# A change to a kernel

A Trainium2 kernel in Tile. Each change is traced through the code before it is run; then its result is given, and at the end why.

## The inputs

From the reference program:

~~~python
D_MODEL = 1024
BATCH = 1
SEQ = 512
DEPTH = 1
SB_HEADS = 8
SB_HEAD_DIM = 64
SB_WIDTH = SB_HEADS * SB_HEAD_DIM
SB_BLOCK = 128
POOL_WINDOWS = (2, 4, 8, 16)
POOL_GROUPS = 4
POOL_GROUP_DIM = 64
POOL_WIDTH = POOL_GROUPS * POOL_GROUP_DIM
GM_GROUPS = 4
GM_GROUP_DIM = 64
GM_WIDTH = GM_GROUPS * GM_GROUP_DIM
GM_CHUNK = 128
N_BRANCH = 3
D_FF = 4 * D_MODEL
RMS_EPS = 1e-6
IN_SIZES = (SB_WIDTH, SB_WIDTH, SB_WIDTH, POOL_WIDTH, GM_WIDTH, GM_WIDTH, N_BRANCH * D_MODEL)
D_IN = sum(IN_SIZES)
IN_SPLITS = tuple(int(s) for s in np.cumsum(IN_SIZES)[:-1])
kernel_name = "hybrid_stickbreak_pool_gmlp_block"
_drawn_inputs = setup_inputs
def setup_inputs(seed: int = 0) -> dict:
    key = jax.random.key(seed)
    ks = jax.random.split(key, 18)
    def nrm(k, shape, scale):
        return jax.random.normal(k, shape, jnp.float32) * scale
    def gain(k, shape):
        return 1.0 + 0.05 * jax.random.normal(k, shape, jnp.float32)
    return {
        "x": nrm(ks[0], (BATCH, SEQ, D_MODEL), 1.0),
        "w_in": nrm(ks[1], (DEPTH, D_MODEL, D_IN), D_MODEL ** -0.5),
        "w_pool": nrm(ks[2], (DEPTH, POOL_GROUPS, POOL_GROUP_DIM, POOL_GROUP_DIM), POOL_GROUP_DIM ** -0.5),
        "pool_scale": gain(ks[3], (DEPTH, POOL_WIDTH)),
        "gm_gain": gain(ks[4], (DEPTH, GM_WIDTH)),
        "w_spatial": nrm(ks[5], (DEPTH, GM_GROUPS, GM_CHUNK, GM_CHUNK), GM_CHUNK ** -0.5),
        "b_spatial": gain(ks[6], (DEPTH, GM_GROUPS, GM_CHUNK)),
        "w_br_sb": nrm(ks[7], (DEPTH, SB_WIDTH, D_MODEL), SB_WIDTH ** -0.5),
        "w_br_pool": nrm(ks[8], (DEPTH, POOL_WIDTH, D_MODEL), POOL_WIDTH ** -0.5),
        "w_br_gm": nrm(ks[9], (DEPTH, GM_WIDTH, D_MODEL), GM_WIDTH ** -0.5),
        "w_out": nrm(ks[10], (DEPTH, D_MODEL, D_MODEL), D_MODEL ** -0.5),
        "g_mix_pre": gain(ks[11], (DEPTH, D_MODEL)),
        "g_mix_post": gain(ks[12], (DEPTH, D_MODEL)),
        "g_ff_pre": gain(ks[13], (DEPTH, D_MODEL)),
        "g_ff_post": gain(ks[14], (DEPTH, D_MODEL)),
        "w_ff_in": nrm(ks[15], (DEPTH, D_MODEL, D_FF), D_MODEL ** -0.5),
        "w_ff_out": nrm(ks[16], (DEPTH, D_FF, D_MODEL), D_FF ** -0.5),
    }
def setup_inputs(seed=0):
    import zlib
    import numpy as np
    out = dict(_drawn_inputs(seed))
    spreads = {}
    factors = {'gm_gain': 4.758, 'b_spatial': 3.078}
    for name, (base, spread) in spreads.items():
        noise = np.random.default_rng([zlib.crc32(name.encode()), seed]).standard_normal(out[name].shape)
        drawn = base * np.exp(spread * noise) if base else spread * noise
        out[name] = __import__('jax').numpy.asarray(drawn.astype(out[name].dtype))
    for name, factor in factors.items():
        out[name] = (out[name] * factor).astype(out[name].dtype)
    return out
~~~

## The kernel

This version passes the check below.

~~~python
from contextlib import ExitStack
from itertools import chain
import concourse.bass as bass
import concourse.tile as tile
from concourse import mybir
from concourse._compat import with_exitstack
from concourse.masks import make_identity
F32 = mybir.dt.float32
F32R = mybir.dt.float32r
BF16 = mybir.dt.bfloat16
I32 = mybir.dt.int32
AF = mybir.ActivationFunctionType
ALU = mybir.AluOpType
PSUM = bass.MemoryType.PSUM
P = 128
T = 512
D = 1024
NT = T // P
KD = D // P
HEADS = 8
DH = 64
FF = 4096
EPS = 1e-6
GELU_C = 0.044715
GELU_S = 1.5957691216057308
C_Q, C_K, C_V, C_P, C_U, C_GV, C_G = 0, 512, 1024, 1536, 1792, 2048, 2304
CHUNK = 1024
AHEAD = 3
ORDERED = True
NO_SYNC = mybir.DependencyInfo(mybir.DependencyClass.NoSync, mybir.DependencyReason.DATA)
RAW, HL = 3, 6
FILLS = (2, 1, 2, 6)
WARM = 13
V_ORDER = [("x", 0), ("w",), (0, 0), ("x", 1), ("w",), (0, 1), (1, 0), (1, 1), ("w",), (0, 2), (1, 2),
           ("x", 2), (2, 0), (2, 1), (2, 2), ("w",), (0, 3), (1, 3), (2, 3), ("x", 3), (3, 0), (3, 1),
           (3, 2), (3, 3)]
@with_exitstack
def trunk_layer(ctx: ExitStack, tc: tile.TileContext, x, w_in, w_pool, pool_scale, gm_gain,
                w_spatial, b_spatial, w_br_sb, w_br_pool, w_br_gm, w_out, g_mix_pre,
                g_mix_post, g_ff_pre, g_ff_post, w_ff_in, w_ff_out, out):
    nc = tc.nc
    x2 = x[0]
    o2 = out[0]
    cst = ctx.enter_context(tc.tile_pool(name="cst", bufs=1))
    wp = ctx.enter_context(tc.tile_pool(name="wp", bufs=1))
    sb = ctx.enter_context(tc.tile_pool(name="sb", bufs=1))
    sm = ctx.enter_context(tc.tile_pool(name="sm", bufs=4))
    RINGS = {"main": 18, "out": 16, "tmp": 12, "nb": 2, "be": 2, "a": 4}
    def slot(ring, name, dt=F32):
        return sb.tile([P, T], dt, name=name, tag=ring, bufs=RINGS[ring])
    last = []
    def pe(op, *args, **kw):
        i = op(*args, **kw).ins
        if ORDERED and last:
            tc.add_manual_dep(i, last[0].name, NO_SYNC, reason="order of the program")
        last[:] = [i]
    w_in_k = w_in[0].rearrange("(k p) n -> p k n", p=P)
    w_out_k = w_out[0].rearrange("(k p) n -> p k n", p=P)
    ff_in_k = w_ff_in[0].rearrange("(k p) n -> p k n", p=P)
    ff_out_k = w_ff_out[0].rearrange("(k p) n -> p k n", p=P)
    br_sb_k = w_br_sb[0].rearrange("(k p) n -> p k n", p=P)
    br_pool_k = w_br_pool[0].rearrange("(k p) n -> p k n", p=P)
    br_gm_k = w_br_gm[0].rearrange("(k p) n -> p k n", p=P)
    plan = []
    def plan_cols(w, c0, n=256):
        first = len(plan)
        for k in range(0, w.shape[1], CHUNK // n):
            plan.append([w[:, k:k + CHUNK // n, c0:c0 + n]])
        return range(first, len(plan))
    use = {}
    use["v"] = plan_cols(w_in_k, C_V, 512)
    def plan_qk(hp):
        for n, w0 in (("q", C_Q), ("k", C_K)):
            plan.append([w_in_k[:, :, w0 + hp * P:w0 + hp * P + P]])
            use[n, hp] = range(len(plan) - 1, len(plan))
    plan_qk(0)
    plan_qk(1)
    use["u"] = plan_cols(w_in_k, C_U)
    plan_qk(2)
    use["gv"] = plan_cols(w_in_k, C_GV)
    plan_qk(3)
    use["p"] = plan_cols(w_in_k, C_P)
    PARTS = 2
    def plan_part(dd):
        for b in (1, 2):
            use["g", b, dd] = plan_cols(w_in_k, C_G + b * D + dd * 256)
        use["br", dd] = range(len(plan), len(plan) + 1)
        plan.append([br_pool_k[:, :, dd * 256:dd * 256 + 256],
                     br_gm_k[:, :, dd * 256:dd * 256 + 256]])
    for dd in range(PARTS):
        plan_part(dd)
    for dd in range(KD // 2):
        if dd >= PARTS:
            plan_part(dd)
        use["g", 0, dd] = plan_cols(w_in_k, C_G + dd * 256)
        use["sb", dd] = range(len(plan), len(plan) + 1)
        plan.append([br_sb_k[:, :, dd * 256:dd * 256 + 256]])
    for hf in range(2):
        use["wo", hf] = plan_cols(w_out_k, hf * 512, 512)
    NB = 4
    FT = FF // P // NB
    for b in range(NB):
        for f in range(0, FT, 2):
            use["f1", b, f] = plan_cols(ff_in_k, (b * FT + f) * P)
        for hf in range(2):
            use["f2", b, hf] = plan_cols(ff_out_k[:, b * FT:(b + 1) * FT, :], hf * 512, 512)
    loaded, made = [], []
    def load_chunk():
        raw = wp.tile([P, CHUNK], F32, name="raw", bufs=RAW)
        at = 0
        for v in plan[len(loaded)]:
            _, a, b = v.shape
            nc.sync.dma_start(raw[:, at:at + a * b].rearrange("p (a b) -> p a b", a=a), v)
            at += a * b
        loaded.append(raw)
    def split_chunk():
        raw = loaded[len(made)]
        hi = wp.tile([P, CHUNK], F32R, name="whi", bufs=HL)
        lo = wp.tile([P, CHUNK], F32R, name="wlo", bufs=HL)
        nc.scalar.copy(hi, raw)
        nc.vector.tensor_sub(lo, raw, hi.bitcast(F32))
        at = 0
        outs = []
        for v in plan[len(made)]:
            _, a, b = v.shape
            outs.append(tuple(t[:, at:at + a * b].rearrange("p (a b) -> p a b", a=a)
                              for t in (hi, lo)))
            at += a * b
        made.append(outs)
        if len(loaded) < len(plan):
            load_chunk()
    class Weights:
        def __init__(self, key, part=0, keep=True):
            self.chunks, self.part, self.keep = use[key], part, keep
            self.tiles = [(i, k) for i in self.chunks
                          for k in range(plan[i][part].shape[1])]
        def __len__(self):
            return len(self.tiles)
        def __getitem__(self, k):
            i, j = self.tiles[k]
            live = self.chunks.start if self.keep else i
            while len(made) < min(len(plan), i + 1 + AHEAD, live + HL):
                split_chunk()
            h, l = made[i][self.part]
            return h[:, j, :], l[:, j, :]
    def split(src, hi, lo, scale=None):
        if scale is None:
            nc.scalar.copy(hi, src)
            nc.vector.tensor_sub(lo, src, hi.bitcast(F32))
        else:
            nc.scalar.activation(hi, src, AF.Copy, scale=scale)
            nc.vector.scalar_tensor_tensor(lo, src, scale, hi.bitcast(F32), ALU.mult,
                                           ALU.subtract)
    def mm3(ps, left, right, first, last):
        (lh, ll), (rh, rl) = left, right
        pe(nc.tensor.matmul, ps, lhsT=lh, rhs=rh, start=first, stop=False)
        pe(nc.tensor.matmul, ps, lhsT=lh, rhs=rl, start=False, stop=False)
        pe(nc.tensor.matmul, ps, lhsT=ll, rhs=rh, start=False, stop=last)
    def cut(pair, s):
        return pair[0][:, s], pair[1][:, s]
    def rstd(ssq, n, name):
        v = sm.tile([P, 1], F32, name=name + "v")
        nc.vector.tensor_scalar(v, ssq, 1.0 / n, EPS, ALU.mult, ALU.add)
        r = sm.tile([P, 1], F32, name=name + "r")
        nc.gpsimd.tensor_tensor(r, v, mhalf, ALU.pow)
        return r
    def rstd2(two, name):
        s = sm.tile([P, 1], F32, name=name + "s")
        nc.vector.tensor_add(s, two[:, 0:1], two[:, 1:2])
        return rstd(s, D, name)
    def square_sum(src, acc):
        nc.scalar.activation(slot("tmp", "junk"), src, AF.Square, accum_out=acc)
    def norm(xt, gain):
        two = sm.tile([P, 2], F32, name="n2")
        for g in range(2):
            square_sum(xt[g], two[:, g:g + 1])
        r = rstd2(two, "n")
        hn = []
        for g in range(2):
            hn.append(slot("tmp", "hn"))
            nc.vector.scalar_tensor_tensor(hn[g], xt[g], r, gain[g], ALU.mult, ALU.mult)
        return hn
    def transpose_to(hn, hT, t, banks):
        for g in range(2):
            pt = banks(g).rearrange("p (j t) -> p j t", j=4)
            for j in range(4):
                pe(nc.tensor.transpose, pt[:, j, :], hn[g][:, j * P:(j + 1) * P], ident)
            ks, ts_ = slice(4 * g, 4 * g + 4), slice(t * P, (t + 1) * P)
            split(pt, hT[0][:, ks, ts_], hT[1][:, ks, ts_])
    def load_x(t, ring):
        xt = [slot(ring, "xt") for _ in range(2)]
        for g in range(2):
            nc.sync.dma_start(xt[g], x2[t * P:(t + 1) * P, g * T:(g + 1) * T])
        return xt
    def bcast_row(src, tiles):
        for g, t in enumerate(tiles):
            n = t.shape[1]
            nc.sync.dma_start(
                t, src[g * n:(g + 1) * n].rearrange("(o n) -> o n", o=1).broadcast_to([P, n]))
        return tiles
    psum = ctx.enter_context(tc.tile_pool(name="psum", bufs=1, space=PSUM))
    def bank(tag, name, dt=F32):
        return psum.tile([P, T], dt, name=name, tag=tag,
                         bufs={"mm": 3, "z": 2, "tr": 2, "av": 1}[tag])
    xts = [load_x(0, "out")]
    grow = [slot("nb", "grow") for _ in range(2)]
    for g in range(2):
        nc.vector.memset(grow[g], 0.0)
        nc.sync.dma_start(grow[g][:1, :], g_mix_pre[:, g * T:(g + 1) * T])
    load_chunk()
    load_chunk()
    xts.append(load_x(1, "out"))
    load_chunk()
    xts.append(load_x(2, "out"))
    xts.append(load_x(3, "out"))
    warm = slot("a", "warm").bitcast(BF16)[:, :T]
    nc.vector.memset(warm, 0.0)
    wps = bank("av", "warm")
    for _ in range(WARM):
        pe(nc.tensor.matmul, wps, lhsT=warm[:, :P], rhs=warm, start=True, stop=True)
    ident = cst.tile([P, P], F32, name="ident")
    make_identity(nc, ident)
    mhalf = cst.tile([P, 1], F32, name="mhalf")
    nc.gpsimd.memset(mhalf, -0.5)
    ones = slot("be", "ones")[:, :P]
    nc.vector.memset(ones, 1.0)
    zeros = cst.tile([P, 1], F32, name="zeros")
    nc.gpsimd.memset(zeros, 0.0)
    def act_pair():
        return tuple(sb.tile([P, KD, T], F32R, name=f"hT{n}", tag=f"hT{n}", bufs=1)
                     for n in range(2))
    if True:
        gpre = [bank("tr", "gpre") for _ in range(2)]
        for g in range(2):
            pe(nc.tensor.matmul, gpre[g], lhsT=ones, rhs=grow[g], start=True, stop=True)
        hT = act_pair()
        def h_at(k, ts_=slice(0, T)):
            return hT[0][:, k, ts_], hT[1][:, k, ts_]
        wv = Weights("v")
        vT = [None] * NT
        psv = [None] * NT
        def v_part(t, c):
            if c == 0:
                psv[t] = bank("mm", "psv")
            for k in range(2 * c, 2 * c + 2):
                mm3(psv[t], h_at(k, slice(t * P, (t + 1) * P)), wv[k], k == 0, k == KD - 1)
            if c == len(use["v"]) - 1:
                vT[t] = [slot("main", "v", F32R).rearrange("p (h a d) -> p h a d", h=4, a=2)
                         for _ in range(2)]
                for g in range(2):
                    split(psv[t][:, g * 256:(g + 1) * 256].rearrange("p (h d) -> p h d", h=4),
                          vT[t][g][:, :, 0, :], vT[t][g][:, :, 1, :])
        def norm_tile(t):
            transpose_to(norm(xts[t], gpre), hT, t, lambda g: bank("z", "trx"))
        for step in V_ORDER:
            if step[0] == "x":
                norm_tile(step[1])
            elif step[0] == "w":
                split_chunk()
            else:
                v_part(*step)
        def proj(wk, c):
            ps = bank("mm", "psc")
            for k in range(KD):
                mm3(ps, cut(wk[k], slice(c, c + P)), h_at(k), k == 0, k == KD - 1)
                yield
            return ps
        oT = [None] * 4
        qk = [None] * 4
        HALF = (slice(0, DH), slice(DH, P))
        def qk_pair(hp):
            up, dn = HALF
            ps = yield from proj(Weights(("q", hp)), 0)
            xq = [slot("main", "xq", F32R) for _ in range(2)]
            ql = slot("tmp", "ql", F32R)
            nc.scalar.copy(xq[0], ps)
            nc.vector.tensor_sub(ql, ps, xq[0].bitcast(F32))
            nc.scalar.copy(xq[1][dn, :], ps[dn, :])
            nc.scalar.copy(xq[0][dn, :], ql[up, :])
            nc.scalar.copy(xq[1][up, :], ql[dn, :])
            ps = yield from proj(Weights(("k", hp)), 0)
            kh = [slot("main", "kh", F32R) for _ in range(2)]
            kl = slot("main", "kl", F32R)
            nc.scalar.copy(kh[0], ps)
            nc.vector.tensor_sub(kl, ps, kh[0].bitcast(F32))
            nc.scalar.copy(kh[1][up, :], ps[dn, :])
            nc.scalar.copy(kh[1][dn, :], ps[dn, :])
            nc.scalar.copy(kh[0][dn, :], ps[up, :])
            qk[hp] = xq, kh, kl
        def stick_scores(hp, i):
            xq, kh, kl = qk[hp]
            n = (i + 1) * P
            tsl = slice(i * P, n)
            zs = [bank("z", "z") for _ in range(2)]
            for j in range(2):
                pe(nc.tensor.matmul, zs[j][:, :n], lhsT=xq[j][:, tsl], rhs=kh[j][:, :n], start=True,
                                 stop=False)
            for j in range(2):
                pe(nc.tensor.matmul, zs[j][:, :n], lhsT=xq[j][HALF[j], tsl], rhs=kl[HALF[j], :n],
                                 start=False, stop=True)
            res = []
            for j in range(2):
                nb, be = slot("nb", "nb"), slot("be", "be")
                nc.scalar.activation(nb[:, :n], zs[j][:, :n], AF.Sigmoid, scale=-0.125)
                nc.scalar.activation(be[:, :n], zs[j][:, :n], AF.Sigmoid, scale=0.125)
                for tile_, fill in ((nb, 1.0), (be, 0.0)):
                    nc.gpsimd.affine_select(tile_[:, n - P:n], tile_[:, n - P:n], [[-1, P]],
                                            ALU.is_ge, fill, base=-1, channel_multiplier=1)
                nc.vector.tensor_tensor_scan(nb[:, :n][:, ::-1], nb[:, :n][:, ::-1],
                                             zeros.broadcast_to([P, n]), 1.0, ALU.mult, ALU.add)
                nc.vector.tensor_mul(be[:, :n - 1], be[:, :n - 1], nb[:, 1:n])
                res.append(be)
            return res
        def stick_transpose(i, be):
            pt = bank("tr", "pt").rearrange("p (s t) -> p s t", s=NT)
            for s in range(i + 1):
                pe(nc.tensor.transpose, pt[:, s, :], be[:, s * P:(s + 1) * P], ident)
            parts = []
            for s0 in range(0, i + 1, 2):
                s1 = min(s0 + 2, i + 1)
                a = slot("a", "a", F32R).rearrange("p (s a t) -> p s a t", s=2, a=2)
                split(pt[:, s0:s1, :], a[:, :s1 - s0, 0, :], a[:, :s1 - s0, 1, :])
                parts.append(a)
            return parts
        def stick_values(hp, i, parts, of):
            av = bank("av", "av").rearrange("p (j a t) -> p j a t", j=2, a=2)
            for j in range(2):
                hd = 2 * hp + j
                for s in range(i + 1):
                    vv = vT[s][hd // 4][:, hd % 4, :, :].rearrange("p a d -> p (a d)")
                    pe(nc.tensor.matmul, av[:, j, :, :], lhsT=vv, rhs=parts[j][s // 2][:, s % 2, :, :],
                                     start=s == 0, stop=s == i)
            low = slot("tmp", "low")[:DH, :2 * P].rearrange("p (j t) -> p j t", j=2)
            nc.scalar.copy(low, av[DH:P, :, 0, :])
            nc.vector.tensor_add(low, av[0:DH, :, 0, :], low)
            for j in range(2):
                nc.vector.tensor_add(of[HALF[j], i * P:(i + 1) * P], av[0:DH, j, 1, :],
                                     low[:, j, :])
        def attention(fill):
            units = [(hp, i) for hp in range(4) for i in range(NT)]
            be = parts = of = None
            for u in range(len(units) + 1):
                if u:
                    hp0, i0 = units[u - 1]
                    parts = []
                    for j in range(2):
                        parts.append(stick_transpose(i0, be[j]))
                        fill(FILLS[j])
                if u < len(units):
                    hp, i = units[u]
                    while qk[hp] is None:
                        fill(1)
                    be = stick_scores(hp, i)
                fill(FILLS[2])
                if u:
                    if i0 == 0:
                        of = slot("tmp", "of")
                    stick_values(hp0, i0, parts, of)
                    if i0 == NT - 1:
                        oT[hp0] = slot("out", "oh", F32R), slot("out", "ol", F32R)
                        split(of, *oT[hp0])
                fill(FILLS[3])
        wsr = slot("tmp", "wsr").rearrange("p (g t) -> p g t", g=4)
        nc.sync.dma_start(wsr, w_spatial[0].rearrange("g t p -> t g p"))
        bsp = cst.tile([P, 2, P], F32, name="bsp")
        for g in range(4):
            nc.sync.dma_start(bsp[(g % 2) * DH:(g % 2) * DH + DH, g // 2, :],
                              b_spatial[0, g:g + 1, :].broadcast_to([DH, P]))
        gmg, = bcast_row(gm_gain[0], [cst.tile([P, 256], F32, name="gmg")])
        wsp = slot("out", "wsh", F32R), slot("out", "wsl", F32R)
        def spatial_weights():
            pw = bank("tr", "pw").rearrange("p (g t) -> p g t", g=4)
            for g in range(4):
                pe(nc.tensor.transpose, pw[:, g, :], wsr[:, g, :], ident)
            wsf = slot("tmp", "wsf")
            nc.scalar.copy(wsf, pw.rearrange("p g t -> p (g t)"))
            nc.gpsimd.affine_select(wsf.rearrange("p (g t) -> p g t", g=4),
                                    wsf.rearrange("p (g t) -> p g t", g=4), [[0, 4], [1, P]],
                                    ALU.is_ge, 0.0, base=0, channel_multiplier=-1)
            split(wsf, *wsp)
        def gelu(dst, ps):
            raw, q = slot("tmp", "ge0"), slot("tmp", "ge1")
            nc.scalar.copy(raw, ps)
            nc.scalar.activation(q, raw, AF.Square, scale=GELU_C ** 0.5)
            nc.vector.scalar_tensor_tensor(q, q, 1.0, raw, ALU.add, ALU.mult)
            nc.scalar.activation(q, q, AF.Sigmoid, scale=GELU_S)
            nc.vector.tensor_mul(dst, q, raw)
        gu = [None] * 2
        gm = [None] * 2
        vn = [None] * 2
        def gating_u():
            wk = Weights("u")
            for a in range(2):
                ps = yield from proj(wk, a * P)
                gu[a] = slot("tmp", "gu")
                gelu(gu[a], ps)
        def gating_v():
            wk = Weights("gv")
            for b in range(2):
                ps = bank("mm", "psgv")
                for c in range(2):
                    t = 2 * b + c
                    for k in range(KD):
                        mm3(ps[:, c * 256:(c + 1) * 256], h_at(k, slice(t * P, (t + 1) * P)),
                            wk[k], k == 0, k == KD - 1)
                        if k % 2:
                            yield
                gv = slot("tmp", "gv")
                gelu(gv, ps)
                for c in range(2):
                    cs = slice(c * 256, (c + 1) * 256)
                    ssq = sm.tile([P, 1], F32, name="gssq")
                    nc.scalar.activation(slot("tmp", "junk")[:, :256], gv[:, cs], AF.Square,
                                         accum_out=ssq)
                    r = rstd(ssq, 256, "g")
                    nc.vector.scalar_tensor_tensor(gv[:, cs], gv[:, cs], r, gmg, ALU.mult,
                                                   ALU.mult)
                vn[b] = slot("out", "vnh", F32R), slot("out", "vnl", F32R)
                split(gv, *vn[b])
        def gating_mix():
            for a in range(2):
                og = slot("tmp", "og")
                for b in range(2):
                    ps = bank("mm", "pmix")
                    for c in range(2):
                        cs = slice(c * 256 + a * P, c * 256 + a * P + P)
                        mm3(ps[:, c * 256:(c + 1) * 256], cut(vn[b], cs),
                            cut(wsp, slice(a * 256, (a + 1) * 256)), True, True)
                    yield
                    pv = ps.rearrange("p (c g t) -> p c g t", c=2, g=2)
                    for j in range(2):
                        rs = slice(j * DH, (j + 1) * DH)
                        nc.vector.tensor_add(
                            og[rs, b * 256:(b + 1) * 256].rearrange("p (c t) -> p c t", c=2),
                            pv[rs, :, j, :], bsp[rs, a:a + 1, :].broadcast_to([DH, 2, P]))
                nc.vector.tensor_mul(og, og, gu[a])
                gm[a] = slot("out", "gmh", F32R), slot("out", "gml", F32R)
                split(og, *gm[a])
        pool = [None] * 2
        wpb = slot("a", "wpb")[:, :2 * P].rearrange("p (a d) -> p a d", a=2)
        wph = cst.tile([P, 2, P], F32R, name="wph")
        wpl = cst.tile([P, 2, P], F32R, name="wpl")
        psc = cst.tile([P, 2], F32, name="psc")
        inv = cst.tile([P, 2, 16], F32, name="inv")
        nc.gpsimd.memset(wpb, 0.0)
        for g in range(4):
            rs = slice((g % 2) * DH, (g % 2) * DH + DH)
            nc.sync.dma_start(wpb[rs, g // 2, rs], w_pool[0, g])
        nc.sync.dma_start(psc, pool_scale[0].rearrange("(a p o) -> p a o", p=P, o=1))
        def pool_constants():
            cnt_i = cst.tile([P, 16], I32, name="cnt_i")
            nc.gpsimd.iota(cnt_i, [[1, 16]], base=1, channel_multiplier=0)
            for g in range(4):
                rs = slice((g % 2) * DH, (g % 2) * DH + DH)
                nc.vector.tensor_scalar(inv[rs, g // 2, :], cnt_i[rs, :], float(2 << g), None,
                                        ALU.min)
            nc.vector.reciprocal(inv, inv)
            split(wpb, wph, wpl)
        pooled_p = [None] * 2
        def pooling():
            wk = Weights("p")
            for a in range(2):
                tok = slot("tmp", "tok")
                ps = yield from proj(wk, a * P)
                nc.scalar.copy(tok, ps)
                def shifted_add(src, step, rows):
                    dst = slot("tmp", "win")
                    nc.vector.tensor_add(dst[rows, step:], src[rows, step:], src[rows, :-step])
                    nc.vector.tensor_copy(dst[rows, :step], src[rows, :step])
                    if rows.start:
                        nc.vector.tensor_copy(dst[:rows.start, :], src[:rows.start, :])
                    return dst
                every, upper = slice(0, P), slice(DH, P)
                cur = tok
                for step, rows in (((1, every), (2, every), (4, every), (8, upper)) if a else
                                   ((1, every), (2, upper))):
                    cur = shifted_add(cur, step, rows)
                pooled = slot("tmp", "pooled")
                for j in range(2):
                    rs = slice(j * DH, (j + 1) * DH)
                    nc.vector.scalar_tensor_tensor(pooled[rs, :], cur[rs, :],
                                                   1.0 / float(2 << (2 * a + j)), tok[rs, :],
                                                   ALU.mult, ALU.subtract)
                first = sm.tile([P, 16], F32, name="first")
                nc.vector.tensor_mul(first, cur[:, :16], inv[:, a, :])
                nc.vector.tensor_sub(pooled[:, :16], first, tok[:, :16])
                pooled_p[a] = slot("tmp", "ph", F32R), slot("tmp", "pl", F32R)
                split(pooled, *pooled_p[a])
        def pool_mix():
            for a in range(2):
                mx = bank("mm", "psm")
                mm3(mx, (wph[:, a, :], wpl[:, a, :]), pooled_p[a], True, True)
                yield
                pool[a] = slot("out", "plh", F32R), slot("out", "pll", F32R)
                split(mx, *pool[a], scale=psc[:, a:a + 1])
        accs = [None] * KD
        mT = [None] * KD
        def gate(b, dd):
            wk = Weights(("g", b, dd))
            res = []
            for e in range(2):
                ps = yield from proj(wk, e * P)
                sg = slot("tmp", "sg")
                nc.scalar.activation(sg, ps, AF.Sigmoid)
                res.append(sg)
            return res
        def branch(w, e, rhs, sg):
            ps = bank("mm", "psb")
            for k in range(len(rhs)):
                mm3(ps, cut(w[k], slice(e * P, (e + 1) * P)), rhs[k], k == 0, k == len(rhs) - 1)
                yield
            nc.vector.tensor_mul(sg, ps, sg)
        def merge_two(dd):
            s1 = yield from gate(1, dd)
            if dd == 0:
                yield from pool_mix()
            s2 = yield from gate(2, dd)
            bp, bg = (Weights(("br", dd), n) for n in range(2))
            for e in range(2):
                yield from branch(bp, e, pool, s1[e])
                yield from branch(bg, e, gm, s2[e])
                nc.vector.tensor_add(s1[e], s1[e], s2[e])
                accs[2 * dd + e] = s1[e]
        def merge_attention(dd):
            s0 = yield from gate(0, dd)
            bs = Weights(("sb", dd))
            for e in range(2):
                d = 2 * dd + e
                yield from branch(bs, e, oT, s0[e])
                nc.vector.tensor_add(s0[e], accs[d], s0[e])
                mT[d] = slot("main", "mh", F32R), slot("main", "ml", F32R)
                split(s0[e], *mT[d])
        def run(work):
            for _ in work:
                pass
        work = chain(qk_pair(1), gating_u(), qk_pair(2), gating_v(), qk_pair(3), gating_mix(), pooling(),
                     *[merge_two(dd) for dd in range(PARTS)])
        def fill(n):
            for _ in range(n):
                next(work, None)
        run(qk_pair(0))
        spatial_weights()
        pool_constants()
        attention(fill)
        run(work)
        for dd in range(KD // 2):
            if dd >= PARTS:
                run(merge_two(dd))
            run(merge_attention(dd))
    x1 = [load_x(t, "out") for t in range(NT)]
    gpost = bcast_row(g_mix_post[0], [slot("nb", "gpost") for _ in range(2)])
    gfpre = bcast_row(g_ff_pre[0], [slot("be", "gfpre") for _ in range(2)])
    gfpost = bcast_row(g_ff_post[0], [slot("a", "gfpost") for _ in range(2)])
    SETS = {"mm": ("mm", "mm", "mm", "av"), "acc": ("z", "z", "tr", "tr")}
    def bank4(which, i, name):
        return bank(SETS[which][i % 4], name)
    def token_gemm(lhs, key, which, done, by_token, between=None):
        wk = Weights(key, keep=by_token)
        n = len(wk)
        ps = [None] * NT
        step = n if by_token else CHUNK // 512
        for k0 in range(0, n, step):
            for t in range(NT):
                if k0 == 0:
                    ps[t] = bank4(which, t, "acc")
                ts_ = slice(t * P, (t + 1) * P)
                for k in range(k0, k0 + step):
                    mm3(ps[t], cut(lhs[k], ts_), wk[k], k == 0, k == n - 1)
                    if between and k == n // 2 - 1:
                        between(t)
                if k0 + step == n:
                    done(t, ps[t])
    h2 = act_pair()
    def finish_token(t, two, yg):
        r = rstd2(two, "p")
        for g in range(2):
            nc.vector.scalar_tensor_tensor(x1[t][g], yg[g], r, x1[t][g], ALU.mult, ALU.add)
    ygs = [[None, None] for _ in range(NT)]
    hns = [None] * NT
    twos = [cst.tile([P, 2], F32, name=f"two{t}") for t in range(NT)]
    def out_done(hf):
        def done(t, ps):
            square_sum(ps, twos[t][:, hf:hf + 1])
            ygs[t][hf] = slot("out", "yg")
            nc.vector.tensor_mul(ygs[t][hf], ps, gpost[hf])
            if hf and t != 2:
                settle(t)
        return done
    def settle(t):
        finish_token(t, twos[t], ygs[t])
        hns[t] = norm(x1[t], gfpre)
    def turn(t):
        transpose_to(hns[t], h2, t, lambda g: bank4("acc", 2 * t + g, "trx"))
    def turn_before(t):
        if t >= 2:
            turn(t - 2)
        if t == 3:
            settle(2)
    token_gemm(mT, ("wo", 0), "acc", out_done(0), False)
    token_gemm(mT, ("wo", 1), "mm", out_done(1), True, turn_before)
    def ff_in(ps, wk, e, ts_):
        for k in range(KD):
            mm3(ps[:, ts_], cut(wk[k], slice(e * P, (e + 1) * P)),
                (h2[0][:, k, ts_], h2[1][:, k, ts_]), k == 0, k == KD - 1)
    def ff_act(ps):
        rl = slot("tmp", "rl")
        nc.scalar.activation(rl, ps, AF.Relu)
        nc.vector.tensor_mul(rl, rl, rl)
        a = slot("main", "ah", F32R), slot("main", "al", F32R)
        split(rl, *a)
        return a
    ys = [[None, None] for _ in range(NT)]
    for b in range(NB):
        aT = []
        first = 0
        if b == 0:
            first = 4
            halves = slice(0, T // 2), slice(T // 2, T)
            wks = [Weights(("f1", b, f)) for f in (0, 2)]
            pss = [bank4("mm", f, "psf") for f in range(first)]
            for f in range(first):
                ff_in(pss[f], wks[f // 2], f % 2, halves[0])
                if f % 2:
                    turn(2 + f // 2)
            for f in range(first):
                ff_in(pss[f], wks[f // 2], f % 2, halves[1])
                aT.append(ff_act(pss[f]))
        for f in range(first, FT):
            if f % 2 == 0:
                wk = Weights(("f1", b, f))
            ps = bank4("mm", f, "psf")
            ff_in(ps, wk, f % 2, slice(0, T))
            aT.append(ff_act(ps))
        def ff_done(hf, b=b):
            def done(t, ps):
                if b == 0:
                    ys[t][hf] = slot("out", "ys")
                    nc.scalar.copy(ys[t][hf], ps)
                else:
                    nc.vector.tensor_add(ys[t][hf], ps, ys[t][hf])
                if b == NB - 1:
                    square_sum(ys[t][hf], twos[t][:, hf:hf + 1])
                    nc.vector.tensor_mul(ys[t][hf], ys[t][hf], gfpost[hf])
                    if hf:
                        finish_token(t, twos[t], ys[t])
                        for g in range(2):
                            nc.sync.dma_start(o2[t * P:(t + 1) * P, g * T:(g + 1) * T], x1[t][g])
            return done
        for hf in range(2):
            token_gemm(aT, ("f2", b, hf), ("acc", "mm")[hf], ff_done(hf), b == NB - 1 and hf == 1)
_INS = ["x", "w_in", "w_pool", "pool_scale", "gm_gain", "w_spatial", "b_spatial", "w_br_sb",
        "w_br_pool", "w_br_gm", "w_out", "g_mix_pre", "g_mix_post", "g_ff_pre", "g_ff_post",
        "w_ff_in", "w_ff_out"]
_OUTS = [((1, 512, 1024), "float32")]
def kernel(**inputs):
    import numpy as _np
    import concourse.bacc as _bacc
    import concourse.tile as _tile
    from concourse import mybir as _mybir
    from concourse.bass_utils import run_bass_kernel_spmd as _run
    nc = _bacc.Bacc("TRN2", target_bir_lowering=False, num_devices=1)
    arrays, args = {}, []
    for name in _INS:
        a = _np.ascontiguousarray(inputs[name])
        arrays[f"in_{name}_dram"] = a
        args.append(nc.dram_tensor(f"in_{name}_dram", a.shape, _mybir.dt.from_np(a.dtype),
                                   kind="ExternalInput").ap())
    for i, (shape, dtype) in enumerate(_OUTS):
        dt = _mybir.dt.from_np(_np.dtype(dtype))
        args.append(nc.dram_tensor(f"out_{i}_dram", shape, dt, kind="ExternalOutput").ap())
    with _tile.TileContext(nc) as tc:
        trunk_layer(tc, *args)
    r = _run(nc, [arrays], core_ids=[0])
    return r.results[0]["out_0_dram"]
~~~

## The check

Each version is built for the chip and then run in the instruction-level simulator with its race detector on. The run must end, and the outputs must be finite and agree with the reference within bounds. A version can fail by a data race, a semaphore race, a deadlock, NaN or inf, wrong values, a read of memory that it has not written, or a refusal by the build. The simulator fills memory that was never written with NaN and refuses most reads of bytes that still belong to an earlier tile. Tile gives a tile its slot at its first write; tiles of one tag take their slots in the order in which the code first writes them, while other ready work may be reordered; a deadlock over slots is found when the kernel is built. The race detector takes semaphore waits and drains, with what follows from them, as order. Queue order serves between TensorE's matmuls and transposes, except in the row-tile case below; on another engine it does not order a compute instruction's write after an earlier compute instruction's read, whatever the distance. It also counts as data races, when nothing orders them, two engines on one PSUM bank and 32-partition quadrant, reads included; two matmuls from different row tiles of one tiling mode into one bank and quadrant; and two Pool instructions in which different Q7 cores both read or both write the same 16 partitions, the cores being counted from each operand's start partition. A wait on an engine's compute instruction covers its earlier compute instructions. Most reads of SBUF or PSUM bytes last written under another tensor's name are refused, padding included.

## Change 1, to the kernel above

~~~diff
--- before.py
+++ after.py
@@ -30,10 +30,13 @@
 NO_SYNC = mybir.DependencyInfo(mybir.DependencyClass.NoSync, mybir.DependencyReason.DATA)
 RAW, HL = 3, 6
 FILLS = (2, 1, 2, 6)
+LEAD = 8
 WARM = 13
-V_ORDER = [("x", 0), ("w",), (0, 0), ("x", 1), ("w",), (0, 1), (1, 0), (1, 1), ("w",), (0, 2), (1, 2),
-           ("x", 2), (2, 0), (2, 1), (2, 2), ("w",), (0, 3), (1, 3), (2, 3), ("x", 3), (3, 0), (3, 1),
-           (3, 2), (3, 3)]
+V_ORDER = [("norm", 0), ("split", 1), ("turn", 0), ("split", 0), ("mm", 0, 0), ("norm", 1),
+           ("split", 1), ("mm", 0, 1), ("turn", 1), ("mm", 0, 2), ("norm", 2), ("mm", 1, 0),
+           ("mm", 1, 1), ("split", 0), ("mm", 1, 2), ("turn", 2), ("mm", 0, 3), ("mm", 1, 3),
+           ("norm", 3), ("mm", 2, 0), ("mm", 2, 1), ("turn", 3), ("mm", 2, 2), ("mm", 2, 3),
+           ("mm", 3, 0), ("mm", 3, 1), ("mm", 3, 2), ("mm", 3, 3)]
 @with_exitstack
 def trunk_layer(ctx: ExitStack, tc: tile.TileContext, x, w_in, w_pool, pool_scale, gm_gain,
                 w_spatial, b_spatial, w_br_sb, w_br_pool, w_br_gm, w_out, g_mix_pre,
@@ -113,12 +116,12 @@
             nc.sync.dma_start(raw[:, at:at + a * b].rearrange("p (a b) -> p a b", a=a), v)
             at += a * b
         loaded.append(raw)
-    def split_chunk():
+    def split_chunk(engine=nc.vector):
         raw = loaded[len(made)]
         hi = wp.tile([P, CHUNK], F32R, name="whi", bufs=HL)
         lo = wp.tile([P, CHUNK], F32R, name="wlo", bufs=HL)
         nc.scalar.copy(hi, raw)
-        nc.vector.tensor_sub(lo, raw, hi.bitcast(F32))
+        engine.tensor_sub(lo, raw, hi.bitcast(F32))
         at = 0
         outs = []
         for v in plan[len(made)]:
@@ -130,8 +133,8 @@
         if len(loaded) < len(plan):
             load_chunk()
     class Weights:
-        def __init__(self, key, part=0, keep=True):
-            self.chunks, self.part, self.keep = use[key], part, keep
+        def __init__(self, key, part=0, keep=True, ahead=AHEAD):
+            self.chunks, self.part, self.keep, self.ahead = use[key], part, keep, ahead
             self.tiles = [(i, k) for i in self.chunks
                           for k in range(plan[i][part].shape[1])]
         def __len__(self):
@@ -139,7 +142,7 @@
         def __getitem__(self, k):
             i, j = self.tiles[k]
             live = self.chunks.start if self.keep else i
-            while len(made) < min(len(plan), i + 1 + AHEAD, live + HL):
+            while len(made) < min(len(plan), i + 1 + self.ahead, live + HL):
                 split_chunk()
             h, l = made[i][self.part]
             return h[:, j, :], l[:, j, :]
@@ -226,6 +229,7 @@
     nc.vector.memset(ones, 1.0)
     zeros = cst.tile([P, 1], F32, name="zeros")
     nc.gpsimd.memset(zeros, 0.0)
+    nc.scalar.activation(sm.tile([P, 1], F32, name="table"), zeros, AF.Sigmoid)
     def act_pair():
         return tuple(sb.tile([P, KD, T], F32R, name=f"hT{n}", tag=f"hT{n}", bufs=1)
                      for n in range(2))
@@ -236,7 +240,7 @@
         hT = act_pair()
         def h_at(k, ts_=slice(0, T)):
             return hT[0][:, k, ts_], hT[1][:, k, ts_]
-        wv = Weights("v")
+        wv = Weights("v", ahead=0)
         vT = [None] * NT
         psv = [None] * NT
         def v_part(t, c):
@@ -250,15 +254,16 @@
                 for g in range(2):
                     split(psv[t][:, g * 256:(g + 1) * 256].rearrange("p (h d) -> p h d", h=4),
                           vT[t][g][:, :, 0, :], vT[t][g][:, :, 1, :])
-        def norm_tile(t):
-            transpose_to(norm(xts[t], gpre), hT, t, lambda g: bank("z", "trx"))
-        for step in V_ORDER:
-            if step[0] == "x":
-                norm_tile(step[1])
-            elif step[0] == "w":
-                split_chunk()
+        hns = {}
+        for what, *of in V_ORDER:
+            if what == "norm":
+                hns[of[0]] = norm(xts[of[0]], gpre)
+            elif what == "turn":
+                transpose_to(hns[of[0]], hT, of[0], lambda g: bank("z", "trx"))
+            elif what == "split":
+                split_chunk(nc.gpsimd if of[0] else nc.vector)
             else:
-                v_part(*step)
+                v_part(*of)
         def proj(wk, c):
             ps = bank("mm", "psc")
             for k in range(KD):
@@ -539,6 +544,7 @@
             for _ in range(n):
                 next(work, None)
         run(qk_pair(0))
+        fill(LEAD)
         spatial_weights()
         pool_constants()
         attention(fill)
~~~

### Trace

1. The hunks, in order.
- `LEAD = 8` is a new constant. `V_ORDER` is rewritten with norm, turn, split and mm steps.
- `split_chunk(engine=nc.vector)` lets the `lo` subtraction run on Pool (tags `whi`, `wlo`, `raw`).
- `Weights` gains `ahead`, and `wv = Weights("v", ahead=0)`.
- A Sigmoid activation writes a `[P, 1]` tile `table` from pool `sm`.
- The norm loop is split: `hns` holds the `tmp` tiles between norm and turn. PSUM tags are `z` and `mm`.
- `fill(LEAD)` runs 8 steps of `work` before `spatial_weights()`. It moves every later projection, hence tags `mm`, `main` and `tmp`, relative to the attention units.

2. Chunks of V. `plan_cols(w_in_k, C_V, 512)` takes two k per chunk, so there are chunks 0 to 3. `V_ORDER` holds four splits. Made counts: 2 before ("mm",0,0), 3 before ("mm",0,1), 4 before ("mm",1,2). With `ahead=0`, `v_part(t, c)` asks for `c + 1`; the largest early request is ("mm",0,2) with 3, which is met. No implicit split occurs. `("q",0)` is chunk 4 and then asks for `min(.., 8, 10)`, so chunks 4 to 7 are split after the V matmuls in code order. This closes.

3. Pool subtraction. `engine.tensor_sub(lo, raw, hi.bitcast(F32))` has three SBUF operands of equal shape from partition 0, so no PSUM operand reaches Pool. `raw` is loaded by DMA, `hi` by ScalarE just before. Each Q7 core writes its own partitions. Tile supplies the waits. Closed.

4. `table`: `zeros` is memset on the line above; `table` is written once and never read. `hns[t]` is set by norm t before turn t for t = 0..3, and each turn precedes the mm of its tile. `psv` holds three `mm` banks; `psv[3]` comes after the split ending ("mm",0,3). Between norm and turn few `tmp` tiles live (two `hn` per tile, 12 slots). These hold.

5. Now `fill(LEAD)`. Does moving `work` forward by 8 break a ring? The yields of `work`, numbered:
- `qk_pair(1)`: 1 to 16. `gating_u`: 17 to 32. `qk_pair(2)`: 33 to 48.
- `gating_v`: 2 × 2 × 4 = 16, so 49 to 64 (`if k % 2: yield`).
- `qk_pair(3)`: q 65 to 72, k 73 to 80. `gating_mix`: from 81, one per (a, b).
The code after a projection's last yield runs in the next call: `xq` of pair 2 in call 41, `xq` of pair 3 in call 73, `kh` of pair 3 in call 81.

6. Calls done at each point, with `FILLS = (2, 1, 2, 6)`. Unit loop u = 0 does 2 + 6; each later u does 3 before its scores and 8 after, 11 in all. After the change: 8 before attention, 16 after u=0, 27 after u=1, 38 after u=2, 41 before `stick_scores(0,3)` in u=3. After u=5: 71. In u=6: 73 after j=0, 74 after j=1, then `stick_scores(1,2)`, 76, `stick_values(1,1)`, 82 at the end. In u=7: 85 before `stick_scores(1,3)`. Without LEAD that last number is 77. The loop `while qk[hp] is None` adds nothing, since `qk[1]` is set in call 17, before u=4.

7. Ring `main` has 18 slots: 8 for `vT` (two for each of four tokens, live through attention) and 5 per head pair (`xq` 2, `kh` 2, `kl` 1). Two pairs fill it exactly. Call 41: pair 2's first `nc.scalar.copy(xq[0], ps)` precedes `stick_scores(0,3)`, the last reader of pair 0. Is that fatal? The copy parks; PE in between has only the mm3 of k=0 for `("k",2)`, whose bank is the next `mm` bank and whose chunk 11 is already split. The scores then use `z` banks, so PE reaches them, pair 0's five slots are freed and the copy runs. This one resolves.

8. Call 73: pair 3's `xq[0]` needs a `main` slot. Live are `vT` 8, pair 1's 5 and pair 2's 5, so none is free until `stick_scores(1,3)` in u=7 has read pair 1. What must PE issue before those scores? Through `pe`, `tc.add_manual_dep(i, last[0].name, NO_SYNC, ...)` chains every TensorE instruction in code order, so the scores cannot move ahead.

9. TensorE work from call 73 on, against tag `mm` (3 banks):
- The q projection of pair 3 holds one bank. It is released by the copies to `xq` and by the subtraction to `ql`, all waiting on `main`.
- Calls 73 to 80, the k projection, hold a second. It is released by the copies to `kh` and by the subtraction to `kl`, also `main` tiles, after `xq`.
- Call 81 starts `gating_mix`: `ps = bank("mm", "pmix")` for a=0, b=0 takes the third. It is released by `tensor_add(og[...], pv, ...)` in call 82.
- Call 82 then issues mm3 for a=0, b=1 into a fourth `mm` tile. One of the three must be free.

10. Can the first `pmix` bank be freed? `og` is a `tmp` tile. `ql` of pair 3 is a `tmp` tile earlier in the code, first written by `nc.vector.tensor_sub(ql, ps, xq[0].bitcast(F32))`, which needs the blocked `xq[0]`. Tiles of one tag are first written in code order, so `og` waits behind `ql`, as does `low` of `stick_values(1,1)`. The first `pmix` bank stays taken, whatever the number of free `tmp` slots.

11. The cycle: `pmix` b=1 (call 82, end of u=6) waits for an `mm` bank; all three wait, directly or through `ql`, for a `main` slot; that slot waits for `stick_scores(1,3)`; that matmul is chained after `pmix` b=1. Without LEAD, call 77 is the last before these scores, inside the k projection, which uses only two of the banks; that explains why the earlier version got through with the same parked `xq`.

12. Remaining places: `spatial_weights` and `pool_constants` do not share the `mm` tag, so moving 8 projection steps before them is harmless. Later units need no count once u=6 stalls.

13. Weighing: the V phase, Pool subtraction and table warm-up hold. The slot cycle is certain under code-order first writes and the ordered PE chain, and it appears while slots are allotted, before any value is computed. The forecast is a deadlock found by the build.

Verdict before the run: it deadlocks (chance of passing: 6 in 100).

### Result

The version deadlocked.

~~~text
DeadlockException: Deadlock detected!
Tile xq_1259 (needed by I-1262, InstTensorCopy from kernel.py::281) is waiting for a slot of tag 'main' of pool 'sb' (bufs=18); all of that tag's slots are held by kh_635, kh_636, kh_937, kh_938, kl_637, kl_939, v_288, v_289, v_300, v_301, v_360, v_361, v_391, v_392, xq_591, xq_592, xq_860, xq_861.
Tile pmix_1358 (needed by I-1359, InstMatmult from kernel.py::56) is waiting for a slot of tag 'mm' of pool 'psum' (bufs=3); all of that tag's slots are held by pmix_1349, psc_1213, psc_1267.
Tile whi_1651 (needed by I-1653, InstTensorCopy from kernel.py::123) is waiting for a slot of tag 'whi' (without tag= or offset=, a tile's tag is its name) of pool 'wp' (bufs=6); all of that tag's slots are held by whi_1214, whi_1268, whi_1418, whi_1475, whi_1628, whi_975.
Tile raw_1655 (needed by I-1656, InstDMACopy from kernel.py::116) is waiting for a slot of tag 'raw' (without tag= or offset=, a tile's tag is its name) of pool 'wp' (bufs=3); all of that tag's slots are held by raw_1422, raw_1479, raw_1632.
If the tiles on a line above must be live at the same time, raise bufs= for their tag or give some of them another tag.
  line 677, in kernel: with _tile.TileContext(nc) as tc:
~~~

## Trying a fix

Steps 8 to 11 found it: xq_1259 waits for one of 18 `main` slots; pmix_1358 waits for `mm`, held by psc_1213, psc_1267 and pmix_1349. Call 82 must follow `stick_scores(1, 3)`. `LEAD = 8` puts 85 calls before it; 3 puts 80.

~~~diff
--- before.py
+++ after.py
@@ -31,5 +31,5 @@
 RAW, HL = 3, 6
 FILLS = (2, 1, 2, 6)
-LEAD = 8
+LEAD = 3
 WARM = 13
 V_ORDER = [("norm", 0), ("split", 1), ("turn", 0), ("split", 0), ("mm", 0, 0), ("norm", 1),
~~~

Call 80 now ends pair 3's k projection, so only two `mm` banks are parked when `stick_scores(1, 3)` is reached. Call 73 falls after `stick_values(1, 1)`, so its `low` is no longer behind `ql`. Before `stick_scores(0, 3)` 36 calls are done, below 41. SBUF use is unchanged. What remains is a later `tmp` or `out` shift, or a fault in the V phase or Pool split that the deadlock hid; both look closed. Chance of passing: 88 in 100.

The patched version passed the check.

The run confirms that 80 calls before `stick_scores(1, 3)` avoid the deadlock, and that the check finds no other fault at `LEAD = 3`; it was not run on a chip. The patch cures the fault for the check and adds no order. It gives up five of the eight lead calls. A `LEAD` of 4 should also fit by the count, untested, and smaller `FILLS` counts are another place to mend. The V phase and Pool hunks passed together, none tested alone.

## Why change 1 failed

The rule that decides is the check's: tiles of one tag are first written in code order, and here `pe` fixes the TensorE order too. A matmul that waits for a slot therefore holds back every later one, including a reader on which the freeing of that slot depends. Before the change, call 77 was the last before `stick_scores(1,3)`, so pair 3 had taken two `mm` banks and no matmul in front of them needed another.

On a chip. The build stops while the instructions are being ordered, so no program exists and nothing reaches a chip.

The trace in hindsight. Steps 8 to 11 decided it, and they hold. Recounted: yields 16, 32, 48, 64, 80; calls 16, 27, 38, 49, 60, 71, 82, then 85 before `stick_scores(1,3)`; 80 in the patched version. The link of `og` behind `ql` is not named by the message and rests on the first-write rule; the passing run does not test it alone. The trace did not foresee the waiting `whi` and `raw` tiles, likely consequences of the same stall; both waits are gone in the patched version. Its finding that the V phase, the Pool subtraction and the table warm-up hold agrees with that run.

To carry over. When a change moves filler work forward in a program whose TensorE order is pinned, recount at which call each ring's next tile is first written against its slots' last readers, and count how many PSUM banks the parked copies hold before that reader is issued.
